# A change to a kernel

A Trainium2 kernel in raw Bass. Each change is traced through the code before it is run; then its result is given, and at the end why.

## The inputs

From the reference program:

~~~python
D_MODEL = 1024
BATCH = 1
SEQ = 256
DEPTH = 2
HEAD_DIM = 64
A_HEADS = D_MODEL // (4 * HEAD_DIM)
A_VDIM = 2 * HEAD_DIM
B_HEADS = D_MODEL // (2 * HEAD_DIM)
C_HEADS = D_MODEL // HEAD_DIM
Q_BLOCK = 128
N_GROUPS = 4
EXPERTS_PER_GROUP = 4
N_EXPERTS = N_GROUPS * EXPERTS_PER_GROUP
TOP_K = 2
D_EXPERT = D_MODEL
MOE_BLOCK = 128
EPS = 1e-6
N_EVEN = (DEPTH + 1) // 2
N_ODD = DEPTH // 2
kernel_name = 'hybrid_diff_stickbreak_fox_hmoe'
_drawn_inputs = setup_inputs
def setup_inputs(seed: int = 0) -> dict:
    key = jax.random.key(seed)
    ks = iter(jax.random.split(key, 32))
    nrm = lambda shape, scale: jax.random.normal(next(ks), shape, jnp.float32) * scale
    gain = lambda shape: 1.0 + nrm(shape, 0.02)
    d = D_MODEL
    return {
        'x': nrm((BATCH, SEQ, d), 1.0),
        'norm_mix_g': gain((DEPTH, d)),
        'norm_ffn_g': gain((DEPTH, d)),
        'ab_w_in': nrm((N_EVEN, d, 3 * d), d ** -0.5),
        'a_q_gain': gain((N_EVEN, HEAD_DIM)),
        'a_k_gain': gain((N_EVEN, HEAD_DIM)),
        'a_lam_q1': nrm((N_EVEN, HEAD_DIM), 0.1),
        'a_lam_k1': nrm((N_EVEN, HEAD_DIM), 0.1),
        'a_lam_q2': nrm((N_EVEN, HEAD_DIM), 0.1),
        'a_lam_k2': nrm((N_EVEN, HEAD_DIM), 0.1),
        'a_subln_g': gain((N_EVEN, A_VDIM)),
        'ab_w_out': nrm((N_EVEN, d, d), d ** -0.5),
        'c_w_in': nrm((N_ODD, d, 3 * d + C_HEADS), d ** -0.5),
        'c_b_f': jax.random.uniform(next(ks), (N_ODD, C_HEADS), jnp.float32, 2.0, 5.0),
        'c_q_gain': gain((N_ODD, HEAD_DIM)),
        'c_k_gain': gain((N_ODD, HEAD_DIM)),
        'c_w_out': nrm((N_ODD, d, d), d ** -0.5),
        'moe_w_group': nrm((DEPTH, d, N_GROUPS), d ** -0.5),
        'moe_b_group': nrm((DEPTH, N_GROUPS), 0.01),
        'moe_w_router': nrm((DEPTH, d, N_EXPERTS), d ** -0.5),
        'moe_b_router': nrm((DEPTH, N_EXPERTS), 0.01),
        'moe_w_gate': nrm((DEPTH, N_EXPERTS, d, D_EXPERT), d ** -0.5),
        'moe_w_up': nrm((DEPTH, N_EXPERTS, d, D_EXPERT), d ** -0.5),
        'moe_w_down': nrm((DEPTH, N_EXPERTS, D_EXPERT, d), D_EXPERT ** -0.5),
    }
def setup_inputs(seed=0):
    import zlib
    import numpy as np
    out = dict(_drawn_inputs(seed))
    spreads = {}
    factors = {'a_lam_k2': 3.506,
     'c_q_gain': 8.0,
     'c_k_gain': 5.213,
     'moe_b_group': 4.358,
     'moe_b_router': 5.781}
    for name, (base, spread) in spreads.items():
        noise = np.random.default_rng([zlib.crc32(name.encode()), seed]).standard_normal(out[name].shape)
        drawn = base * np.exp(spread * noise) if base else spread * noise
        out[name] = __import__('jax').numpy.asarray(drawn.astype(out[name].dtype))
    for name, factor in factors.items():
        out[name] = (out[name] * factor).astype(out[name].dtype)
    return out
~~~

## The kernel

This version passes the check below. Parts that the changes do not touch are left out, as marked.

~~~python
import math
from contextlib import ExitStack
import concourse.bass as bass
from concourse import mybir
F32 = mybir.dt.float32
F32R = mybir.dt.float32r
BF16 = mybir.dt.bfloat16
I32 = mybir.dt.int32
ALU = mybir.AluOpType
ACT = mybir.ActivationFunctionType
AX_X = mybir.AxisListType.X
P = 128
D = 1024
T = 256
NT = T // P
NC = D // P
HALF = D // 2
SUB = NC // 2
COLS = 512
UNITS = 6
UNIT = SUB * D
HD = 64
A_HEADS, B_HEADS, C_HEADS = 4, 8, 16
JOBS = 8
N_GROUPS, PER_GROUP = 4, 4
N_EXPERTS = N_GROUPS * PER_GROUP
NR = N_GROUPS + N_EXPERTS
RING = 11
SPARE = RING
OWN, OVER_QK, OVER_V, WOUT = range(UNITS, UNITS + 4)
QUAD = 4
QUAD_UNITS = QUAD * UNITS
LAPS = (12, 12)
SLOT_OF_UNIT = [slot for slots in LAPS for slot in range(slots)]
PLACES = [(slot, SLOT_OF_UNIT[:i].count(slot)) for i, slot in enumerate(SLOT_OF_UNIT)]
assert len(PLACES) == QUAD_UNITS and LAPS[0] == RING + 1
USES = [sum(1 for s, _ in PLACES if s == slot) for slot in range(RING + 1)]
SLOTS = 64
ROUNDS = T // SLOTS
EPS = 1e-6
NEG = -1e30
SW = 3 * P
LAYERS = 2
LAM_INIT = 0.8 - 0.6 * math.exp(-0.3 * 0)
STEPS = 2 * UNITS
SCALE = HD ** -0.5
ROOTS_EVEN = 5
BY_HALF = (0, 2, 1, 3)
EVEN_UNITS = [("norm", 0), ("norm", 4), ("v", 0), ("scaled", 8), ("plain", 12), ("v", HALF)]
ODD_UNITS = [("norm", 0), ("norm", 4), ("norm", 8), ("norm", 12), ("v", 0), ("v", HALF)]
PLAN = [EVEN_UNITS, ODD_UNITS]
SPREAD_FROM, SPREAD_TO, SPREAD_AT = (7, 9), (11, 11), (0, 2)
SCORED, ACROSS = 3, (1, 0)
class LayerSignals:
    def __init__(self, nc, ctx, layer, shared):
        def sem(name):
            return ctx.enter_context(nc.semaphore(f"{name}_{layer}"))
# ... lines 58 to 62 left out
        self.out_psum = shared["out_psum"]
        self.x_mixed = shared["x_mixed"]
# ... lines 65 to 69 left out
        self.o_ready = shared["o_ready"]
        self.scores_psum = shared["scores_psum"]
        self.exp_done = shared["exp_done"]
# ... lines 73 to 104 left out
            self.sub_spread = sem("sub_spread")
# ... lines 106 to 112 left out
def trunk(nc, x, norm_mix_g, norm_ffn_g, ab_w_in, a_q_gain, a_k_gain, a_lam_q1, a_lam_k1, a_lam_q2,
          a_lam_k2, a_subln_g, ab_w_out, c_w_in, c_b_f, c_q_gain, c_k_gain, c_w_out, moe_w_group,
          moe_b_group, moe_w_router, moe_b_router, moe_w_gate, moe_w_up, moe_w_down, out):
    with ExitStack() as ctx:
        def sb(name, shape, dt=F32):
            return ctx.enter_context(nc.sbuf_tensor(name, shape, dt))
        def sem(name):
            return ctx.enter_context(nc.semaphore(name))
        def rounded(name, shape, at):
            return nc.alloc_sbuf_tensor_at(name, shape, F32R, offset=at)
# ... lines 123 to 128 left out
        oT = hn[:, :, :].rearrange("p a (b t) -> p (a b) t", t=T)
# ... lines 130 to 170 left out
        def over_bias(name, n, at):
            return nc.alloc_sbuf_tensor_at(name, [96, n], BF16, offset=bias_at + at)
# ... lines 173 to 177 left out
        earlier = sb("earlier", [P, PER_GROUP, PER_GROUP])
# ... lines 179 to 227 left out
        bank = [ctx.enter_context(nc.psum_tensor(f"bank{i}", [P, COLS], F32)) for i in range(8)]
        ACC, GATE, UP, Y, MISC = bank[0:4], bank[4], bank[5], bank[6], bank[7]
        O_BANK, SUM_BANK = bank[6], bank[7]
        SUB_BANKS = [bank[7], bank[4]]
# ... lines 232 to 246 left out
        rest_out = sem("rest_out")
        wout_loaded = sem("wout_loaded")
        logits_psum = sem("logits_psum")
        parts_psum = sem("parts_psum")
        parts_ready = sem("parts_ready")
        rt_shift = sem("rt_shift")
        rt_exp = sem("rt_exp")
        rt_gap = sem("rt_gap")
        rt_gap_exp = sem("rt_gap_exp")
        chosen = sem("chosen")
        squares_summed = sem("squares_summed")
        slots_ready = sem("slots_ready")
        tokens_high = sem("tokens_high")
        tokens_low_made = sem("tokens_low_made")
        rank_psum = sem("rank_psum")
        shared = {name: sem(name) for name in (
            "squared", "rsq_in", "rsq_guess", "hn_ready", "w_high", "w_low",
            "out_psum", "x_mixed", "ht_psum", "ht_ready",
            "proj_psum", "proj_out", "o_psum", "o_ready", "scores_psum", "exp_done")}
        layers = []
        for i in range(LAYERS):
            layers.append(LayerSignals(nc, ctx, i, shared))
        CONSTS = 20
        FIRST_GAINS, GAINS, PARAMS = 16 * 2, 16 * 6, 16 * 13
        ROUTER, FORGET, WIN = 16 * 12, 16 * 9, 16 * 2
        w_in = [ab_w_in[0], c_w_in[0]]
        w_out = [ab_w_out[0], c_w_out[0]]
        norm_steps = [sum(2 for k, _ in units if k == "norm") for units in PLAN]
        SUBLN, SUB_AT = 4, JOBS - 2
        def is_b(layer, job):
            return layer == 0 and job >= A_HEADS
        def score_banks(layer, j):
            first = (2, 4, 0)[(j - A_HEADS) % 3] if is_b(layer, j) else 2 + 2 * (j % 2)
            return bank[first:first + 2]
        def rows(w):
            return w.rearrange("(h p s) n -> h p s n", h=2, s=SUB)
        def whole(layer, u):
            return layer == 0 and u == 0
        def split(layer, u):
            return u if layer == 0 else UNITS - 1 + u + 1
        def win_view(u):
            return ring[u][:, :].rearrange("p (c n) -> p c n", c=NC)
        def wout_view(h):
            return ring[WOUT + h][:, :].rearrange("p (c n) -> p c n", n=D)
        def expert_rhs(u, s, half):
            return ring[u][:, s * D + HALF * half:s * D + HALF * (half + 1)]
        def maps_before(layer, job):
            return job + max(0, job - A_HEADS) if layer == 0 else 2 * job
        def roots_before(layer, which):
            names = ("mix", "qk") + (("sub",) if layer == 0 else ()) + ("ffn0", "ffn1")
            return names.index(which) + 1 + ROOTS_EVEN * layer
        def squares_by(layer, which):
            counts = (("mix", NT if layer == 0 else 2 * NT), ("ffn0", 2), ("ffn1", 2))
            n = 3 * NT * layer
            for name, count in counts:
                n += count
                if name == which:
                    return n
        def scattered_all(quad, q):
            return quad * (4 * QUAD) + (4 * (QUAD - 1) + q + 1)
        def place(k, u):
            return PLACES[UNITS * k + u]
        def turns(quad, k):
            return quad * QUAD + k
        def used(s, quad, k, u):
            slot, lap = place(k, u)
            return s.unit_used[slot], quad * USES[slot] + (lap + 1)
        def spread_by(layer, j):
            groups, first = norm_steps[layer], SPREAD_FROM[layer]
            return min(groups, max(0, -(-groups * (j - first + 1) // (SPREAD_TO[layer] - first))))
        def spread(column, shape):
            return column.to_broadcast(shape)
        def by_chunk(normed, t, h, s):
            return normed[:, t, HALF * h:HALF * (h + 1)].rearrange("p (q s) -> p s q", s=SUB)[:, s, :]
        def gains(table, layer, h, n):
            g = table[:, layer, SUB * h:SUB * (h + 1)]
            return g.rearrange("p (c a) -> p c a", a=1).to_broadcast([P, SUB, n])
        def on_diagonal(maps):
            return maps[:, 0:SW].rearrange("p (b k) -> p b k", b=3)[:, 0:3:2, :]
        def map_cols(i):
            return slice(0, P) if i == 0 else slice(P, SW)
        block = ctx.enter_context(nc.Block())
        @block.sync
        def _(sp):
            for t in range(NT):
                sp.dma_start(x_sb[:, t, :], x[0, t * P:(t + 1) * P, :]).then_inc(x_loaded, 16)
            def load(dst, src, signal):
                sp.dma_start(dst, src).then_inc(signal, 16)
            def load_win(layer, u):
                for h in range(2):
                    sp.dma_start(win_view(u)[:, SUB * h:SUB * (h + 1), :],
                                 rows(w_in[layer])[h, :, :, COLS * u:COLS * (u + 1)]
                                 ).then_inc(layers[layer].unit_loaded[u], 16)
            def load_wout(layer):
                for h in range(2):
                    sp.dma_start(wout_view(h), w_out[layer].rearrange("(h c p) n -> h p c n", h=2,
                                                                      p=P)[h]
                                 ).then_inc(wout_loaded, 16)
            def load_unit(layer, slot, u, e):
                w = (moe_w_gate, moe_w_up, moe_w_down)[u // 2][layer]
                src = w[bass.ds(e, 1)].rearrange("e (h p s) n -> (e h) p (s n)", h=2, s=SUB)[u % 2]
                sp.dma_start(ring[slot][:, :], src).then_inc(layers[layer].unit_loaded[slot], 16)
            def load_gains(g, dst, i, signal):
                for h in range(2):
                    load(dst[:, i, SUB * h:SUB * (h + 1)],
                         g[i].rearrange("(h p s) -> h p s", h=2, s=SUB)[h], signal)
# ... lines 353 to 381 left out
            for layer in range(LAYERS):
# ... lines 383 to 387 left out
                load_unit(layer, OWN, OWN - UNITS, 1)
                sp.wait_ge(s.scores_psum, 2 * JOBS * (layer + 1))
                load_unit(layer, OVER_QK, OVER_QK - UNITS, 1)
                sp.wait_ge(s.o_ready, JOBS * layer + JOBS)
                load_unit(layer, OVER_V, OVER_V - UNITS, 1)
                sp.wait_ge(s.out_psum, 4 * layer + 4)
                for slot in (WOUT, WOUT + 1):
                    load_unit(layer, slot, slot - UNITS, 1)
# ... lines 396 to 421 left out
            for q in range(4):
# ... lines 423 to 427 left out
                sp.dma_start(out[0, t * P:(t + 1) * P, HALF * h:HALF * (h + 1)],
                             x_sb[:, t, HALF * h:HALF * (h + 1)]).then_inc(out_stored, 16)
            sp.wait_ge(out_stored, 64)
        @block.gpsimd
        def _(pool):
            steps = [0]
            def own(ins):
                steps[0] += 1
                ins.then_inc(pool_step, 1)
                pool.wait_ge(pool_step, steps[0])
            made_before = [0]
            def made(ins):
                made_before[0] += 1
                ins.then_inc(consts_made, 1)
                pool.wait_ge(consts_made, made_before[0])
            def select(out_ap, in_ap, pattern, cmp, base, mult, fill):
                return pool.affine_select(out=out_ap, in_=in_ap, pattern=pattern, compare_op=cmp,
                                          fill=fill, base=base, channel_multiplier=mult)
# ... lines 446 to 482 left out
        def _(act):
            act.preload_act_table_set("natural_log_exp_and_others")
            steps = [0]
            def own(ins):
                steps[0] += 1
                ins.then_inc(act_step, 1)
                act.wait_ge(act_step, steps[0])
            def sum_squares(s, t):
                act.activation(qk_flat[:, D * t:D * (t + 1)], x_sb[:, t, :], ACT.Square,
                               accum_out=ssq[:, t:t + 1]).then_inc(squares_summed, 1)
            def weights_high(layer, u):
                s = layers[layer]
                act.wait_ge(s.unit_loaded[u], WIN)
                if u >= 2:
                    act.wait_ge(s.proj_psum, STEPS * layer + 2 * (u - 1))
                for h in range(2):
                    part = slice(SUB * h, SUB * (h + 1))
                    act.activation(w_high[u % 2][:, part, :], win_view(u)[:, part, :],
                                   ACT.Copy).then_inc(s.w_high, 1)
            def root_guess(s, n, r, c0, c1, scale=1.0):
                act.wait_ge(s.rsq_in, n)
                own(act.activation(root_ln[0:r, c0:c1], root_x[0:r, c0:c1], ACT.Ln, scale=scale))
                act.activation(root_y[0:r, c0:c1], root_ln[0:r, c0:c1], ACT.Exp, scale=-0.5
                               ).then_inc(s.rsq_guess, 1)
            def slots_free(layer, j):
                s = layers[layer]
                if j >= 2 and is_b(layer, j - 2):
                    act.wait_ge(s.o_psum, JOBS * layer + j - 1)
                elif j >= 2:
                    act.wait_ge(s.t_psum, maps_before(layer, j - 1))
            def exponentials(layer, j):
                s = layers[layer]
                banks = score_banks(layer, j)
                if is_b(layer, j):
                    if j >= 2 and is_b(layer, j - 2):
                        act.wait_ge(s.t_psum, maps_before(layer, j - 1))
                    elif j >= 2:
                        act.wait_ge(s.o_psum, JOBS * layer + j - 1)
                    z = pT[:, 2 * (j % 2):2 * (j % 2) + 2, :]
                    for m in range(2):
                        act.wait_ge(s.scores_psum, 2 * JOBS * layer + 2 * j + m + 1)
                        last = act.activation(z[:, m, :], banks[m][:, 0:SW], ACT.Abs)
                    own(last)
# ... lines 526 to 528 left out
                for m in range(2):
# ... lines 530 to 534 left out
                    for i in range(NT):
                        k = 2 * m + i
                        last = act.activation(probs[:, slot, map_cols(i)], b[:, map_cols(i)], ACT.Exp,
                                              bias=nmax[:, j % 2, k:k + 1],
                                              accum_out=rsum[:, j % 2, k:k + 1])
                    last.then_inc(s.exp_done, 1)
            def second(layer, j):
                s = layers[layer]
                if is_b(layer, j):
                    slots_free(layer, j)
                    for m in range(2):
                        slot = 2 * (j % 2) + m
                        act.wait_ge(s.t_psum, maps_before(layer, j) + m + 1)
                        act.activation(probs[:, slot, :], score_banks(layer, j)[m][:, 0:SW], ACT.Exp
                                       ).then_inc(s.exp_done, 1)
                    return
                act.wait_ge(s.t_psum, maps_before(layer, j) + 1)
                if j >= 2:
                    act.wait_ge(s.o_psum, JOBS * layer + j - 1)
                act.activation(pT[:, 2 * (j % 2), :], bank[0][:, 0:SW], ACT.Copy).then_inc(s.pt_act, 1)
            def output(layer, j):
                s = layers[layer]
                act.wait_ge(s.o_psum, JOBS * layer + j + 1)
                act.activation(oT[:, j, :], O_BANK[:, 0:T], ACT.Copy).then_inc(s.o_ready, 1)
                if layer == 0 and j < A_HEADS:
                    act.wait_ge(s.o_ready, JOBS * layer + j + 1)
                    act.activation(o_squares[:, j, :], oT[:, j, :], ACT.Square
                                   ).then_inc(s.o_squared, 1)
            for layer in range(LAYERS):
# ... lines 564 to 609 left out
                for t in range(NT):
                    for h in range(2):
                        act.wait_ge(s.x_mixed, 4 * layer + 2 * t + h + 1)
                        act.activation(unread[2 * t + h],
                                       x_sb[:, t, HALF * h:HALF * (h + 1)], ACT.Square,
# ... lines 615 to 623 left out
                def leave_gathered(n):
                    act.wait_ge(s.gathered, n)
                    act.activation(gathered_sb, MISC[:, :], ACT.Copy).then_inc(s.gather_out, 1)
# ... lines 627 to 641 left out
                for q in (2, 3):
                    act.wait_ge(s.scattered, scattered_all(last_quad, q))
                    if layer + 1 == LAYERS:
                        act.activation(x_sb[:, 1, HALF * (q - 2):HALF * (q - 1)], ACC[q][:, :],
                                       ACT.Copy).then_inc(rest_out, 1)
                        continue
                    act.activation(qk_flat[:, HALF * q:HALF * (q + 1)], ACC[q][:, :], ACT.Square,
                                   accum_out=ssq[:, q:q + 1]).then_inc(squares_summed, 1)
                for q in range(2 if layer + 1 < LAYERS else 0):
                    act.wait_ge(s.moe_out, q + 1)
                    act.activation(qk_flat[:, HALF * q:HALF * (q + 1)],
                                   x_sb[:, 0, HALF * q:HALF * (q + 1)], ACT.Square,
                                   accum_out=ssq[:, q:q + 1]).then_inc(squares_summed, 1)
        @block.vector
        def _(dve):
            steps = [0]
            def own(ins):
                steps[0] += 1
                ins.then_inc(dve_step, 1)
                dve.wait_ge(dve_step, steps[0])
            ts, tt, stt = nc.vector.tensor_scalar, nc.vector.tensor_tensor, nc.vector.scalar_tensor_tensor
            def root_in(s, src, r, c0, c1, count):
                ts(root_x[0:r, c0:c1], src, 1.0 / count, EPS, ALU.mult, ALU.add).then_inc(s.rsq_in, 1)
            def root_out(s, n, r, c0, c1):
                xs, ys, tmp = root_x[0:r, c0:c1], root_y[0:r, c0:c1], root_t[0:r, c0:c1]
                dve.wait_ge(s.rsq_guess, n)
                own(stt(tmp, xs, -0.5, ys, ALU.mult, ALU.mult))
                own(tt(tmp, tmp, ys, ALU.mult))
                return stt(ys, tmp, 1.5, ys, ALU.add, ALU.mult)
            def root(s, n, src, r, c0, c1, count):
                root_in(s, src, r, c0, c1, count)
                return root_out(s, n, r, c0, c1)
            def leave_transposed(layer, n, table, groups, first_bank):
                s = layers[layer]
                for g in groups:
                    t, h = g // 2, g % 2
                    place_of_g = g if n else BY_HALF.index(g)
                    dve.wait_ge(s.ht_psum, 8 * layer + 4 * n + place_of_g + 1)
                    tt(hT[:, SUB * h:SUB * (h + 1), P * t:P * (t + 1)],
                       bank[first_bank + g][:, :].rearrange("p (c t) -> p c t", c=SUB),
                       gains(table, layer, h, P), ALU.mult).then_inc(s.ht_ready, 1)
            def mix_norm(layer):
                s = layers[layer]
                dve.wait_ge(squares_summed, squares_by(layer, "mix"))
                if layer == 0:
                    own(root(s, roots_before(layer, "mix"), ssq[:, 0:NT], P, 0, NT, D))
                else:
                    xs, ys, tmp = root_x[:, 0:NT], root_y[:, 0:NT], root_t[:, 0:NT]
                    halves = ssq[:, :].rearrange("p (t h) -> p h t", h=2)
                    stt(xs, halves[:, 0, :], D * EPS, halves[:, 1, :], ALU.add, ALU.add
                        ).then_inc(s.rsq_in, 1)
                    dve.wait_ge(s.rsq_guess, roots_before(layer, "mix"))
                    own(stt(tmp, xs, -0.5 / D, ys, ALU.mult, ALU.mult))
                    own(tt(tmp, tmp, ys, ALU.mult))
                    own(stt(ys, tmp, 1.5, ys, ALU.add, ALU.mult))
                for t in range(NT):
                    ts(rooted[:, t, :], x_sb[:, t, :], root_y[:, t:t + 1], None, ALU.mult
                       ).then_inc(s.hn_ready, 1)
                dve.wait_ge(first_gains, FIRST_GAINS)
                if layer > 0:
                    dve.wait_ge(gains_loaded, GAINS)
                leave_transposed(layer, 0, gain_mix, BY_HALF, 2)
            def mixed_and_normed(layer):
                s = layers[layer]
                def add(q):
                    dve.wait_ge(s.out_psum, 4 * layer + q + 1)
                    xq = x_sb[:, q // 2, HALF * (q % 2):HALF * (q % 2 + 1)]
                    tt(xq, bank[2 + q][:, :], xq, ALU.add).then_inc(s.x_mixed, 1)
                def norm(t):
                    xs, ys, tmp = root_x[:, t:t + 1], root_y[:, t:t + 1], root_t[:, t:t + 1]
                    dve.wait_ge(squares_summed, squares_by(layer, f"ffn{t}"))
                    stt(xs, ssq[:, 2 * t:2 * t + 1], D * EPS, ssq[:, 2 * t + 1:2 * t + 2], ALU.add,
                        ALU.add).then_inc(s.rsq_in, 1)
                    dve.wait_ge(s.rsq_guess, roots_before(layer, f"ffn{t}"))
                    own(stt(tmp, xs, -0.5 / D, ys, ALU.mult, ALU.mult))
                    own(tt(tmp, tmp, ys, ALU.mult))
                    stt(ys, tmp, 1.5, ys, ALU.add, ALU.mult).then_inc(s.hn_ready, 1)
                dve.wait_ge(gains_loaded, GAINS)
                add(0)
                add(1)
                norm(0)
                add(2)
                leave_transposed(layer, 1, gain_ffn, (0, 1), 0)
                nc.vector.tensor_reduce(
                    sum_parts, ident[:, :].rearrange("p (j n) -> p n j", j=4)[:, 0:NR, :], AX_X, ALU.add)
                add(3)
                leave_transposed(layer, 1, gain_ffn, (2, 3), 0)
                dve.wait_ge(parts_psum, NT * (layer + 1))
                nc.vector.tensor_copy(parts[:, P:T], GATE[:, 0:P]).then_inc(parts_ready, 1)
                norm(1)
            def make_tables():
                dve.wait_ge(params_loaded, PARAMS)
                dve.wait_ge(consts_made, CONSTS)
                tt(earlier[:, :, :], desc4[:, :].rearrange("p (a j) -> p a j", a=1).to_broadcast(
                    [P, PER_GROUP, PER_GROUP]),
                   desc4[:, :].rearrange("p (e a) -> p e a", a=1).to_broadcast([P, PER_GROUP, PER_GROUP]),
                   ALU.is_gt)
                own(ts(g_qk[:, :, 0:1], g_qk[:, :, 0:1], SCALE, None, ALU.mult))
                own(ts(g_sub[:, :], g_sub[:, :], 1.0 - LAM_INIT, None, ALU.mult))
                for m in range(2):
                    last = tt(lam_prod[:, m, :], lam_in[:, 2 * m, :], lam_in[:, 2 * m + 1, :], ALU.mult)
# ... lines 743 to 751 left out
            def first(layer, j):
# ... lines 753 to 755 left out
                for m in range(2):
                    slot = 2 * (j % 2) + m
                    dve.wait_ge(s.scores_psum, 2 * JOBS * layer + 2 * j + m + 1)
                    for i in range(NT):
                        k = 2 * m + i
# ... lines 761 to 765 left out
            def second(layer, j):
                s = layers[layer]
                slot = 2 * (j % 2)
                if is_b(layer, j):
# ... lines 770 to 777 left out
                    return
                dve.wait_ge(s.exp_done, 2 * JOBS * layer + 2 * j + 2)
                own(nc.vector.reciprocal(rinv[:, j % 2, :], rsum[:, j % 2, :]))
                if layer == 0:
# ... lines 782 to 797 left out
            def third(layer, j):
                s = layers[layer]
                if layer == 0:
                    return
                dve.wait_ge(s.t_psum, maps_before(layer, j) + 2)
                if j >= 2:
                    dve.wait_ge(s.o_psum, JOBS * layer + j - 1)
                nc.vector.tensor_copy(pT[:, 2 * (j % 2) + 1, :], bank[1][:, 0:SW]).then_inc(s.pt_dve, 1)
            def tokens_low(layer):
                for h in range(2):
                    part = slice(SUB * h, SUB * (h + 1))
                    dve.wait_ge(tokens_high, 2 * layer + h + 1)
                    tt(h_low[:, part, :], hT[:, part, :], h_high[:, part, :].bitcast(F32),
                       ALU.subtract).then_inc(tokens_low_made, 1)
            def weights_low(layer, u):
                s = layers[layer]
                for h in range(2):
                    part = slice(SUB * h, SUB * (h + 1))
                    dve.wait_ge(s.w_high, 2 * split(layer, u) + h - 1)
                    tt(w_low[u][:, part, :], win_view(u)[:, part, :],
                       w_high[u % 2][:, part, :].bitcast(F32), ALU.subtract).then_inc(s.w_low, 1)
# ... lines 819 to 839 left out
            def first_of(row_max, values, out_ap):
                own(tt(rt[:, 3], values, spread(row_max, [P, NT, 4]), ALU.is_equal))
                d = desc4[:, :].rearrange("p (a k) -> p a k", a=1).to_broadcast([P, NT, 4])
                own(tt(rt[:, 4], rt[:, 3], d, ALU.mult))
                own(nc.vector.tensor_reduce(rt[:, 5, :, 0:1], rt[:, 4], AX_X, ALU.max))
                own(tt(out_ap, d, spread(rt[:, 5, :, 0:1], [P, NT, 4]), ALU.is_equal))
# ... lines 846 to 864 left out
                def pairs(k):
                    return beats[:, k].rearrange("p t (e j) -> p t e j", e=PER_GROUP)
# ... lines 867 to 923 left out
            def make_take(layer, n):
                for t in range(NT):
                    last = ts(take[:, t, :], slot_id[:, 0, :],
                              slot_of[:, t, bass.ds(n, 1)], root_y[:, t:t + 1],
                              ALU.is_equal, ALU.mult)
                last.then_inc(layers[layer].take_ready, 1)
            def make_give(layer, n):
                for t in range(NT):
                    last = ts(give[:, t, :], slot_id[:, :, :].rearrange("p a b -> p (a b)"),
                              slot_of[:, t, bass.ds(n, 1)], weight_of[:, t, bass.ds(n, 1)],
                              ALU.is_equal, ALU.mult)
                last.then_inc(layers[layer].give_ready, 1)
            def leave_tokens(layer, n):
                g = gain_ffn[:, layer, :].rearrange("p (h s a) -> p s h a", h=2, a=1)
                dve.wait_ge(layers[layer].xt_psum, n)
                tt(xT, MISC[:, :].rearrange("p (s h t) -> p s h t", s=SUB, h=2),
                   g.to_broadcast([P, SUB, 2, SLOTS]), ALU.mult).then_inc(layers[layer].xt_ready, 1)
# ... lines 941 to 943 left out
            for layer in range(LAYERS):
# ... lines 945 to 951 left out
                for j in range(STEPS):
# ... lines 953 to 986 left out
                    if kind == "scaled":
                        ts(dst, bank[j % 2][:, :], SCALE, None, ALU.mult).then_inc(s.proj_out, 1)
                    else:
                        nc.vector.tensor_copy(dst, bank[j % 2][:, :]).then_inc(s.proj_out, 1)
                    if to_split and j == 0:
                        weights_low(layer, to_split)
# ... lines 993 to 1000 left out
                for i in range(JOBS + 2):
# ... lines 1002 to 1012 left out
                    if layer == 0 and i == SUB_AT + 2:
                        for g in range(2):
                            dve.wait_ge(s.sub_spread, g + 1)
                            o2 = oT[:, 2 * g:2 * g + 2, :].rearrange("p a b -> p (a b)")
                            stt(o2, o2, g_sub[:, :], SUB_BANKS[g][:, :], ALU.mult, ALU.mult
# ... lines 1018 to 1054 left out
        def _(pe):
            mm = nc.tensor.matmul
            def tokens_across(layer, n, groups, first_bank):
                s = layers[layer]
                for g in groups:
                    t, h = g // 2, g % 2
                    if n == 0:
                        pe.wait_ge(s.hn_ready, 4 * layer + t + 1)
                    else:
                        pe.wait_ge(s.x_mixed, 4 * layer + g + 1)
                    for c in range(SUB):
                        last = nc.tensor.transpose(bank[first_bank + g][:, P * c:P * (c + 1)],
                                                   by_chunk((rooted, x_sb)[n], t, h, c), ident[:, :])
                    last.then_inc(s.ht_psum, 1)
            def unread_products(b, source, count):
                for _ in range(count):
                    mm(b[:, :], ident[:, :], source, start=True, stop=True)
            def scores(layer, j):
                s = layers[layer]
                banks = score_banks(layer, j)
                if layer == 0:
                    cq, ck = (j, A_HEADS + j) if j < A_HEADS else (4 + j, 8 + j)
                else:
                    cq, ck = j, JOBS + j
                if is_b(layer, j) and j == A_HEADS + 2:
                    pe.wait_ge(s.pt_act, A_HEADS)
                elif is_b(layer, j) and j > A_HEADS + 2:
                    pe.wait_ge(s.exp_done, 2 * JOBS * layer + 2 * (j - 2))
                elif j >= 2:
                    pe.wait_ge(s.exp_done, 2 * JOBS * layer + 2 * (j - 1))
                if is_b(layer, j):
                    for m in range(2):
                        r = slice(HD * m, HD * (m + 1))
                        mm(banks[m][:, 0:T], qkT[r, ck, 0:P], qkT[r, cq, 0:T], start=True,
                           stop=False, skip_group_check=True)
                    for m in range(2):
                        r = slice(HD * m, HD * (m + 1))
                        mm(banks[m][:, T:SW], qkT[r, ck, P:T], qkT[r, cq, P:T], start=False,
                           stop=False, skip_group_check=True).then_inc(s.scores_psum, 1)
                    return
                for m in range(2):
                    if layer == 0:
                        mm(banks[m][:, 0:SW], ident_bf[:, :], bias_a[:, j, :], start=True, stop=False,
                           skip_group_check=True)
                        continue
                    head = sel_head[:, 2 * j + m:2 * j + m + 1]
                    mm(banks[m][:, 0:SW], head.to_broadcast([96, P]), cum_neg[:, :], start=True,
                       stop=False, skip_group_check=True)
                    mm(on_diagonal(banks[m]), ident_bf[:, :], on_diagonal(mask_causal), start=False,
                       stop=False, skip_group_check=True)
                for i in range(NT):
                    for m in range(2):
                        r = slice(HD * m, HD * (m + 1))
                        last = mm(banks[m][:, map_cols(i)], qkT[r, cq, P * i:P * (i + 1)],
                                  qkT[r, ck, 0:P * (i + 1)], start=False, stop=(i == NT - 1),
                                  skip_group_check=True)
                        if i == NT - 1:
                            last.then_inc(s.scores_psum, 1)
            def across(layer, j):
                s = layers[layer]
                n = maps_before(layer, j)
                for m in range(maps_before(layer, j + 1) - n):
                    slot = 2 * (j % 2) + m
                    pe.wait_ge(s.p_ready, n + m + 1)
                    if is_b(layer, j):
                        b, soft = score_banks(layer, j)[m], pT[:, slot, :]
                        mm(b[:, 0:SW], neg_from[:, :], soft, start=False, stop=False,
                           skip_group_check=True)
                        mm(b[:, P:T], neg_ones[:, :], soft[:, T:SW], start=False, stop=False,
                           skip_group_check=True)
                        mm(on_diagonal(b), ident_bf[:, :], on_diagonal(mask_strict), start=False,
                           stop=True, skip_group_check=True).then_inc(s.t_psum, 1)
                        continue
                    if j >= 1:
                        pe.wait_ge(s.pt_dve if m else s.pt_act, j)
                    for k in range(3):
                        last = nc.tensor.transpose(bank[m][:, P * k:P * (k + 1)],
                                                   probs[:, slot, P * k:P * (k + 1)], ident[:, :])
                    last.then_inc(s.t_psum, 1)
            def weighted_values(layer, j):
                s = layers[layer]
                if is_b(layer, j):
                    pe.wait_ge(s.exp_done, 2 * JOBS * layer + 2 * j + 2)
                else:
                    pe.wait_ge(s.pt_act, j + 1)
                    if layer == 1:
                        pe.wait_ge(s.pt_dve, j + 1)
                if j >= 1:
                    pe.wait_ge(s.o_ready, JOBS * layer + j)
                source = probs if is_b(layer, j) else pT
                slot = 2 * (j % 2)
                if layer == 0 and j < A_HEADS:
                    heads = [(slice(0, P), P * j, P)]
                else:
                    at = HALF + P * (j - A_HEADS) if layer == 0 else P * j
                    heads = [(slice(HD * m, HD * (m + 1)), at + HD * m, HD) for m in range(2)]
                for k in range(NT):
                    for m, (r, col, n) in enumerate(heads):
                        w = source[:, slot + m, 0:T] if k == 0 else source[:, slot + m, T:SW]
                        last = mm(O_BANK[r, P * k:T], v_sb[:, k, col:col + n], w, start=(k == 0),
                                  stop=(k == NT - 1), skip_group_check=True)
                last.then_inc(s.o_psum, 1)
            def sub_sums(s):
                pe.wait_ge(s.o_squared, SUBLN)
                for j in range(SUBLN):
                    last = mm(SUM_BANK[32 * j:32 * (j + 1), 0:T], slide_all[:, 31:63],
                              o_squares[:, j, :], start=True, stop=True, skip_group_check=True)
                last.then_inc(s.o_sumsq, 1)
            def sub_spread(s):
                pe.wait_ge(s.root_done, 2)
                for g in range(2):
                    for c in range(2):
                        h = 32 * (2 * g + c)
                        last = mm(SUB_BANKS[g][:, T * c:T * (c + 1)],
                                  ident[:, h:h + 1].to_broadcast([P, P]), root_y[:, :],
                                  start=(c == 0), stop=True, skip_group_check=True)
                    last.then_inc(s.sub_spread, 1)
            pe.wait_ge(consts_made, 1)
            for layer in range(LAYERS):
# ... lines 1174 to 1192 left out
                def spread_roots(g0, g1):
                    for g in range(g0, g1):
                        if g >= 4:
                            pe.wait_ge(s.root_applied, g - 3)
                        for c in range(2):
                            for m in range(2):
                                k = 2 * (2 * g + c) + m
                                last = mm(bank[2 + g % 4][HD * m:HD * (m + 1), T * c:T * (c + 1)],
                                          sel_head[:, k:k + 1].to_broadcast([96, HD]),
                                          root_parts[:, :], start=True, stop=True)
                        last.then_inc(s.root_spread, 1)
                def sums(j):
                    pe.wait_ge(s.squared, norm_steps[0] * layer + j)
                    for half in range(2):
                        c = 2 * (j - 1) + half
                        last = mm(SUM_BANK[0:96, 0:T], slide[:, 30 - 2 * c:126 - 2 * c],
                                  squares[(j - 1) % 2][:, T * half:T * (half + 1)],
                                  start=(c == 0), stop=(c == 2 * normed - 1))
                    last.then_inc(s.sumsq_psum, 1)
                def first_scores():
                    if layer == 1:
                        pe.wait_ge(s.cum_ready, 1)
                    else:
                        pe.wait_ge(tables_made, A_HEADS)
                    pe.wait_ge(s.root_applied, normed)
                    scores(layer, 0)
                    scores(layer, 1)
                for j in range(STEPS):
# ... lines 1221 to 1233 left out
                    for n, (w, x_part) in enumerate(products):
# ... lines 1235 to 1238 left out
                        if j == normed and n == 1:
                            sums(j)
                        if n == SPREAD_AT[layer]:
                            if spread_by(layer, j):
                                pe.wait_ge(s.root_done, 1)
                            spread_roots(spread_by(layer, j - 1), spread_by(layer, j))
                        if (j, n) == (STEPS - 1, 0):
                            first_scores()
                        if (j, n) == (STEPS - 1, 2):
                            scores(layer, 2)
                            if ACROSS[layer]:
                                pe.wait_ge(s.proj_out, STEPS * layer + STEPS - 1)
                                across(layer, 0)
                        final = n == len(products) - 1
                        for half in range(1 if kind == "v" else 2):
                            for c in range(NC):
                                if kind == "v":
                                    t = j % 2
                                    last = mm(bank[j % 2][:, :], x_part[:, c, P * t:P * (t + 1)],
                                              w[:, c, :], start=(n == 0 and c == 0),
                                              stop=(final and c == NC - 1))
                                    continue
                                col = P * (2 * (j % 2) + half)
                                if whole(layer, u) and c == SUB and half == 0 and j == 0:
                                    pe.wait_ge(s.ht_ready, 8 * layer + 4)
                                last = mm(bank[j % 2][:, T * half:T * (half + 1)],
                                          w[:, c, col:col + P], x_part[:, c, :],
                                          start=(n == 0 and half == 0 and c == 0),
                                          stop=(final and c == NC - 1), skip_group_check=True)
                    last.then_inc(s.proj_psum, 1)
                    if 1 <= j < normed:
                        sums(j)
                pe.wait_ge(s.proj_out, STEPS * layer + STEPS)
                for i in range(JOBS + 2):
                    if SCORED <= i + 1 < JOBS:
                        scores(layer, i + 1)
                    if i >= 2:
                        weighted_values(layer, i - 2)
                    if layer == 0 and i == SUB_AT:
                        sub_sums(s)
                    if 1 + ACROSS[layer] <= i < JOBS + 1:
                        across(layer, i - 1)
                    if layer == 0 and i == SUB_AT + 2:
                        sub_spread(s)
                if layer == 0:
                    pe.wait_ge(s.sub_applied, 2)
                pe.wait_ge(wout_loaded, 32 * (layer + 1))
                pe.wait_ge(s.o_ready, JOBS * layer + JOBS)
                pe.wait_ge(s.exp_done, 2 * JOBS * layer + 2 * JOBS)
                for q in range(4):
                    t, h = q // 2, q % 2
                    for c in range(NC):
                        last = mm(bank[2 + q][:, :], oT[:, c, P * t:P * (t + 1)],
                                  wout_view(c // SUB)[:, c % SUB, HALF * h:HALF * (h + 1)], start=(c == 0),
                                  stop=(c == NC - 1))
                    last.then_inc(s.out_psum, 1)
                    if q == 2:
                        tokens_across(layer, 1, (0, 1), 0)
                if layer == 0:
                    pe.wait_ge(router_loaded, ROUTER)
                def logit_parts(b, t):
                    for h in range(2):
                        pe.wait_ge(s.ht_ready, 8 * layer + 4 + 2 * t + h + 1)
                        for j in range(SUB):
                            c = SUB * h + j
                            at = NR * (NC * layer + c)
                            last = mm(b[32 * j:32 * (j + 1), 0:P], router[:, at:at + 32],
                                      hT[:, c, P * t:P * (t + 1)], start=(h == 0), stop=(h == 1),
                                      skip_group_check=True)
                    last.then_inc(parts_psum, 1)
                def residual(q):
                    mm(ACC[q][:, :], ident[:, :], x_sb[:, q // 2, HALF * (q % 2):HALF * (q % 2 + 1)],
                       start=True, stop=False, skip_group_check=True)
                tokens_across(layer, 1, (2,), 0)
                logit_parts(MISC, 0)
                tokens_across(layer, 1, (3,), 0)
                residual(0)
                logit_parts(GATE, 1)
                residual(1)
                pe.wait_ge(parts_ready, NT * (layer + 1))
                for t in range(NT):
                    last = mm(Y[:, COLS - NR * (t + 1):COLS - NR * t], parts[:, P * t:P * (t + 1)],
                              sum_parts, start=True, stop=True)
                last.then_inc(logits_psum, 1)
                residual(2)
                unread_products(UP, x_sb[:, 0, 0:COLS], 1)
                pe.wait_ge(chosen, layer + 1)
                ranks = [(0, [(before_bf, 0)]), (1, [(ones_bf, 0), (before_bf, 1)]),
                         (2, [(ones_bf, 0), (ones_bf, 1)])]
                for k, terms in ranks:
                    for n, (w, t) in enumerate(terms):
                        last = mm(Y[:, N_EXPERTS * k:N_EXPERTS * (k + 1)], w[:, :], chosen_bf[:, t, :],
                                  start=(n == 0), stop=(n == len(terms) - 1))
                last.then_inc(rank_psum, 1)
                residual(3)
                def gather(n):
                    pe.wait_ge(s.take_ready, n)
                    for t in range(NT):
                        for h in range(2):
                            last = mm(MISC[SLOTS * h:SLOTS * (h + 1), :], take[:, t, :],
                                      x_sb[:, t, HALF * h:HALF * (h + 1)],
                                      start=(t == 0), stop=(t == NT - 1))
                    last.then_inc(s.gathered, 1)
                def tokens_out(n):
                    pe.wait_ge(s.gather_out, n)
                    for c in range(SUB):
                        part = gathered_sb.rearrange("p (q s) -> p s q", s=SUB)[:, c, :]
                        last = nc.tensor.transpose(MISC[:, P * c:P * (c + 1)], part, ident[:, :])
                    last.then_inc(s.xt_psum, 1)
                def two_halves(b, left, quad, turn, units):
                    for h, u in enumerate(units):
                        slot, lap = place(turn, u)
                        pe.wait_ge(s.unit_loaded[slot], quad * (USES[slot] * 16)
                                   + ((WIN if slot < UNITS else 0) + 16 * (lap + 1)))
                        for k in range(SUB):
                            for half in range(2):
                                last = mm(b[SLOTS * half:SLOTS * (half + 1), :], left(h, k),
                                          expert_rhs(slot, k, half), start=(h == 0 and k == 0),
                                          stop=(h == 1 and k == SUB - 1))
                        last.then_inc(s.unit_used[slot], 1)
                def scatter(count, k):
                    pe.wait_ge(s.giveT_ready, count)
                    pe.wait_ge(s.y_out, count)
                    for t in range(NT):
                        for half in range(2):
                            r = slice(SLOTS * half, SLOTS * (half + 1))
                            mm(ACC[2 * t + half][:, :], giveT[k % 2][r, P * t:P * (t + 1)],
                               y[r, :], start=False, stop=False, skip_group_check=True
                               ).then_inc(s.scattered, 1)
# ... lines 1368 to 1401 left out
INPUTS = ["x", "norm_mix_g", "norm_ffn_g", "ab_w_in", "a_q_gain", "a_k_gain", "a_lam_q1", "a_lam_k1",
# ... lines 1403 to 1405 left out
def kernel(**inputs):
# ... lines 1407 to 1411 left out
    for name in INPUTS:
        a = np.ascontiguousarray(inputs[name])
        arrays[f"in_{name}"] = a
        args.append(nc.dram_tensor(f"in_{name}", a.shape, mybir.dt.from_np(a.dtype),
                                   kind="ExternalInput").ap())
    args.append(nc.dram_tensor("out_0", (1, T, D), F32, kind="ExternalOutput").ap())
# ... lines 1418 to 1421 left out
~~~

## The check

Each version is built for the chip and then run in the instruction-level simulator with its race detector on. The run must end, and the outputs must be finite and agree with the reference within bounds. A version can fail by a data race, a semaphore race, a deadlock, NaN or inf, wrong values, a read of memory that it has not written, or a refusal by the build. The simulator fills memory that was never written with NaN and refuses most reads of bytes that still belong to an earlier tile.

## Change 1, to the kernel above

~~~diff
--- before.py
+++ after.py
@@ -278,6 +278,8 @@
         def score_banks(layer, j):
             first = (2, 4, 0)[(j - A_HEADS) % 3] if is_b(layer, j) else 2 + 2 * (j % 2)
             return bank[first:first + 2]
+        def out_bank(layer, q):
+            return bank[(5, 4, 2, 3)[q] if layer == 0 else 2 + q]
         def rows(w):
             return w.rearrange("(h p s) n -> h p s n", h=2, s=SUB)
         def whole(layer, u):
@@ -706,7 +708,7 @@
                 def add(q):
                     dve.wait_ge(s.out_psum, 4 * layer + q + 1)
                     xq = x_sb[:, q // 2, HALF * (q % 2):HALF * (q % 2 + 1)]
-                    tt(xq, bank[2 + q][:, :], xq, ALU.add).then_inc(s.x_mixed, 1)
+                    tt(xq, out_bank(layer, q)[:, :], xq, ALU.add).then_inc(s.x_mixed, 1)
                 def norm(t):
                     xs, ys, tmp = root_x[:, t:t + 1], root_y[:, t:t + 1], root_t[:, t:t + 1]
                     dve.wait_ge(squares_summed, squares_by(layer, f"ffn{t}"))
@@ -1269,29 +1271,43 @@
                     if 1 <= j < normed:
                         sums(j)
                 pe.wait_ge(s.proj_out, STEPS * layer + STEPS)
-                for i in range(JOBS + 2):
+                chunks = (4, 5, 0, 1, 2, 3, 6, 7) if layer == 0 else tuple(range(NC))
+                def out_products(q, n0, n1):
+                    t, h = q // 2, q % 2
+                    for n in range(n0, n1):
+                        c = chunks[n]
+                        last = mm(out_bank(layer, q)[:, :], oT[:, c, P * t:P * (t + 1)],
+                                  wout_view(c // SUB)[:, c % SUB, HALF * h:HALF * (h + 1)], start=(n == 0),
+                                  stop=(n == NC - 1))
+                    if n1 == NC:
+                        last.then_inc(s.out_psum, 1)
+                for i in range(JOBS):
                     if SCORED <= i + 1 < JOBS:
                         scores(layer, i + 1)
                     if i >= 2:
                         weighted_values(layer, i - 2)
                     if layer == 0 and i == SUB_AT:
                         sub_sums(s)
-                    if 1 + ACROSS[layer] <= i < JOBS + 1:
+                    if 1 + ACROSS[layer] <= i:
                         across(layer, i - 1)
-                    if layer == 0 and i == SUB_AT + 2:
-                        sub_spread(s)
+                if layer == 0:
+                    sub_spread(s)
+                across(layer, JOBS - 1)
+                pe.wait_ge(wout_loaded, 32 * (layer + 1))
+                pe.wait_ge(s.o_ready, JOBS * layer + JOBS - 2)
+                pe.wait_ge(s.exp_done, 2 * JOBS * layer + 2 * (JOBS - 1))
+                out_products(0, 0, 2)
+                weighted_values(layer, JOBS - 2)
                 if layer == 0:
                     pe.wait_ge(s.sub_applied, 2)
-                pe.wait_ge(wout_loaded, 32 * (layer + 1))
+                out_products(0, 2, NC - 2)
+                weighted_values(layer, JOBS - 1)
+                out_products(0, NC - 2, NC - 1)
                 pe.wait_ge(s.o_ready, JOBS * layer + JOBS)
                 pe.wait_ge(s.exp_done, 2 * JOBS * layer + 2 * JOBS)
-                for q in range(4):
-                    t, h = q // 2, q % 2
-                    for c in range(NC):
-                        last = mm(bank[2 + q][:, :], oT[:, c, P * t:P * (t + 1)],
-                                  wout_view(c // SUB)[:, c % SUB, HALF * h:HALF * (h + 1)], start=(c == 0),
-                                  stop=(c == NC - 1))
-                    last.then_inc(s.out_psum, 1)
+                out_products(0, NC - 1, NC)
+                for q in range(1, 4):
+                    out_products(q, 0, NC)
                     if q == 2:
                         tokens_across(layer, 1, (0, 1), 0)
                 if layer == 0:
~~~

### Trace

1. The diff, hunk by hunk.
   - Hunk 1 adds `out_bank`: layer 0 maps q=0..3 to banks 5, 4, 2, 3. Layer 1 keeps banks 2, 3, 4, 5.
   - Hunk 2 makes the VectorE `add(q)` read `out_bank(layer, q)`.
   - Hunk 3 shortens the PE job loop to i=0..7. `sub_spread` moves ahead of `across(7)`, and `weighted_values(6)` moves after it. Product q=0 is cut into chunk ranges 0-2, 2-6, 6-7 and 7-8. The waits on `wout_loaded`, `o_ready`, `exp_done` and `sub_applied` move.

2. Coverage of the loop. In layer 0 `ACROSS` is 1, so `across(0)` runs during the projections and i=2..7 gives `across(1..6)`. In layer 1 i=1..7 gives `across(0..6)`. The added line gives `across(7)` once. `weighted_values(i - 2)` runs for 0..5, then 6 and 7 explicitly. `scores` still ends with job 7 at i=6. `out_psum` rises once per q, at `n1 == NC`, so each layer adds 4, as `4 * layer + q + 1` expects. No call is lost or doubled.

3. Is bank 5 free for q=0 in layer 0? B jobs use `(2, 4, 0)[(j - A_HEADS) % 3]`: job 4 has 2,3; job 5 has 4,5; job 6 has 0,1; job 7 has 2,3. Bank 5 was last read for job 5, by the `Exp` of ACT `second`. The new wait is `exp_done >= 0 + 2 * 7 = 14`. Two increments per job make 14 mean that jobs 0 to 6 are done, job 5 included. The earlier score reads feed that `Exp` through `p_ready` and `t_psum`. The first matmul into bank 5 is ordered.

4. Is bank 2 free for q=0 in layer 1? Jobs 6 and 7 use banks 2,3 and 4,5. The wait is `exp_done >= 16 + 14 = 30`, so job 6's exponentials have read bank 2, and the row maximum they take as bias came earlier. Jobs 0 to 6 account for 14 of layer 1's 16 increments. Job 7 may still be read in banks 4,5; the PE enters those only after `exp_done >= 32`.

5. Does `sub_spread` now overwrite bank 4 too soon? It writes banks 7 and 4. Its old position followed `weighted_values(6)`, with `exp_done >= 14`. Now `weighted_values(5)` at i=7 waits `exp_done >= 12`, which covers job 5, the last user of bank 4. Bank 7 holds the sums whose root gives `root_done`, waited for at 2. Both banks are covered.

6. Are the oT chunks ready when read? Layer 0 order is `(4, 5, 0, 1, 2, 3, 6, 7)`.
   - Chunks 4 and 5 need `output(4)` and `output(5)`: `o_ready >= 6` covers them.
   - Chunks 0..3 are rewritten in place by the `stt` on `o2`, for g=0 and g=1. They are read after `sub_applied >= 2`. While that rewrite runs, the PE reads only chunks 4 and 5, which are other bytes.
   - Chunk 6 is read after `weighted_values(7)`, whose own `o_ready >= 7` covers `output(6)`.
   - Chunk 7 follows `o_ready >= 8`.
   
   In layer 1 the values are 14, 15 and 16: chunks 0..5 after 14, chunk 6 after 15, chunk 7 after 16. `wout_loaded >= 32 * (layer + 1)`, which is all of that layer's loads, now precedes the first weight read.

7. Can the interleaved accumulation lose a partial sum? A start clears a whole bank over the written quadrants, as the Trainium skill says under PSUM. Between pieces of q=0 the PE writes only bank 6. Bank 5 (layer 0) or bank 2 (layer 1) gets one start, at n=0, and one stop, at n=7. The sum survives, and chunk order changes only fp32 rounding.

8. Remaining q in layer 0. Bank 4 for q=1 follows `sub_applied >= 2`, so VectorE has finished reading the spread. Banks 2 and 3 for q=2,3 follow `exp_done >= 16`, job 7's last read. Adds read banks 5, 4, 2, 3 in the same q order, each behind its `out_psum` value, while the PE is in the next bank.

9. Later writers assumed the old mapping; does one meet an unread product?
   - `tokens_across(layer, 1, (0, 1), 0)` writes banks 0 and 1, which no product uses.
   - Group 2 writes bank 2 after `x_mixed >= 3`; `add(2)` is now what reads bank 2, so it is finished.
   - Group 3 writes bank 3 after `x_mixed >= 4`, which is `add(3)` on bank 3.
   - `logit_parts(GATE, 1)` writes bank 4 after `ht_ready` 7; VectorE reaches that after every add, `add(1)` on bank 4 included.
   - `unread_products(UP, ...)` writes bank 5 after `parts_ready`, past `add(0)`.
   
   The permutation agrees with all of them. The destination `unread` of ACT's squares is defined in left-out lines, so its placement is not settled here.

10. Does the reorder close a wait cycle at `across(7)` before `weighted_values(6)`? For layer 1, `across(7)` needs `pt_act` and `pt_dve` at 7, from ACT `second(6)` and VectorE `third(6)`. These wait `o_psum >= 8 + 5`, that is `weighted_values(4)`, which is issued. Layer 0 `exponentials(7)` waits `t_psum` for `across(5)`; issued too. ACT `second(7)` waits `o_psum >= 6`, `weighted_values(5)`; issued. The wait for `o_ready` 6 needs `output(5)`, whose `o_psum` 6 exists. The printed bodies give no cycle.

11. Does `sub_spread` ahead of `across(7)` deadlock through `root_done`? It needs the VectorE root and an ACT guess. `o_sumsq` is supplied by `sub_sums` at i=6. If ACT made its guess after `second(7)`, which waits for `across(7)`, the PE would block for ever. ACT's loop (lines 564 to 609) and part of VectorE's (1002 to 1012) are left out. VectorE consumes the spread at i=8, so a root made at i=7 would not meet the hazard. Printed lines show no such dependence, but neither do they exclude it.

12. DMA loads. `OVER_V` waits `o_ready` 8, after all weighted values; the wout slots are refilled after `out_psum` 4, after the last weight read. Bringing the `wout_loaded` wait forward needs the load issued without waiting on jobs 6 and 7; `load_wout` has no internal wait, though its call site is unseen.

13. Weighing. No race, stale read or lost sum was found. The riskiest new access is the early start in bank 5 or 2, closed by `pe.wait_ge(s.exp_done, 2 * JOBS * layer + 2 * (JOBS - 1))`. The main residual risk is a hang at `root_done`, resting on unseen order. The forecast is a pass.

Verdict before the run: it passes the check (chance of passing: 86 in 100).

### Result

The version passed the check. It also gave the right result on a Trainium2 chip.

## Why change 1 passed

A near version failed with a data race:

~~~text
PsumBankConflict: PSUM bank conflict (core 0): PE WRITE(bank4) and the earlier DVE READ(bank4) both use PSUM bank 4, partitions 0-31, and nothing orders them: the earlier instruction is DVE instruction #125 and engine PE is only synchronized with DVE instructions through #123.
[cut]
~~~

From that version to this one:

~~~diff
--- before.py
+++ after.py
@@ -280,5 +280,5 @@
             return bank[first:first + 2]
         def out_bank(layer, q):
-            return bank[(4, 5, 2, 3)[q] if layer == 0 else 2 + q]
+            return bank[(5, 4, 2, 3)[q] if layer == 0 else 2 + q]
         def rows(w):
             return w.rearrange("(h p s) n -> h p s n", h=2, s=SUB)
~~~

In layer 0 `sub_spread` writes `SUB_BANKS = [bank[7], bank[4]]`, and VectorE's `stt` reads them at `SUB_BANKS[g]` for g = 0 and 1. The change issues `out_products(0, 0, 2)` after `sub_spread` but before `pe.wait_ge(s.sub_applied, 2)`, so the first product must avoid banks 7 and 4. `return bank[(5, 4, 2, 3)[q] if layer == 0 else 2 + q]` puts it in bank 5. That bank was last used by job 5, and the new wait makes `exp_done` at least 14, which covers jobs 0 to 6. Bank 4 belongs to q=1, issued after the `sub_applied` wait.

The near version had `(4, 5, 2, 3)`, so q=0 wrote bank 4 with nothing waiting for the `stt`. Its message says so: PE write against DVE read #125 on bank 4, PE synchronized only through #123. The pair is likely the first q=0 matmul and the g=1 `stt`; the message does not name them. The old code waited for `sub_applied` before all four products.

The deciding rule comes from the message and the Trainium skill's PSUM page: two engines on one bank and quadrant must be ordered. The near version on a chip: not run.

The trace in hindsight. The forecast was right. Step 8 decided it: "Bank 4 for q=1 follows `sub_applied >= 2`", together with step 3 for bank 5 (`exp_done >= 14`). Step 6 also saw that the rewrite overlaps the first two chunks, which is the window the near version fell into. 

Recounted: `exp_done` 14 and 30, `o_ready` 6, 7, 8 and 14, 15, 16, `o_psum` 13 and 6, and the bank tables all agree with the code.

Steps 9, 10, 11 and 12 rested partly on left-out lines: where `unread` lies, ACT's loop order, when `root_done` comes, and where `load_wout` is called. The pass settles in the simulator that none of these breaks the run.

To carry over. When part of a matmul group is moved ahead of a wait, list the PSUM banks whose readers that wait covered, and check that the early part writes none of them unless a wait ahead of it covers those readers too. Here the early part of q=0 may write bank 5, but not bank 4, before `sub_applied`.
